# A change to a kernel

A Trainium2 kernel in raw Bass. Each change is traced through the code before it is run; then its result is given, and at the end why.

## The inputs

From the reference program:

~~~python
D_MODEL = 1024
BATCH = 1
SEQ = 256
DEPTH = 2
GRID_W = 64
CTX_LEN = 256
ROPE_BASE = 10000.0
EPS = 1e-6
N_MOD = 6
N_EVEN = (DEPTH + 1) // 2
N_ODD = DEPTH // 2
ATTN_BLK = 128
CONV_W = 4
CONV_PAD = (2, 1)
MLA_HEADS = 8
MLA_NOPE = 64
MLA_ROPE = 32
MLA_QK = MLA_NOPE + MLA_ROPE
MLA_V = 64
MLA_Q_RANK = 384
MLA_KV_RANK = 256
LRU_WIDTH = 512
LRU_BLOCKS = 8
LRU_BLOCK_DIM = LRU_WIDTH // LRU_BLOCKS
LRU_C = 8.0
AB_IN = MLA_Q_RANK + MLA_KV_RANK + MLA_ROPE + 2 * LRU_WIDTH
AB_OUT = MLA_HEADS * MLA_V + LRU_WIDTH
SWA_HEADS = 8
SWA_KV_HEADS = 2
SWA_HD = 64
WINDOW = 128
SSD_HEADS = 8
SSD_HD = 64
SSD_INNER = SSD_HEADS * SSD_HD
SSD_STATE = 128
SSD_GROUPS = 2
SSD_CHUNK = 128
SSD_CONV_DIM = SSD_INNER + 2 * SSD_GROUPS * SSD_STATE
CD_IN = SWA_HEADS * SWA_HD + 2 * SWA_KV_HEADS * SWA_HD + SSD_INNER + SSD_CONV_DIM + 2 * SSD_HEADS
CD_OUT = SWA_HEADS * SWA_HD + SSD_INNER
N_EXPERTS = 32
N_GROUPS = 4
EXPERTS_PER_GROUP = N_EXPERTS // N_GROUPS
TOP_K = 2
~~~

The reference program's inputs, by name, type and shape:

~~~text
x: float32 [1, 256, 1024]
c: float32 [1, 1024]
ctx: float32 [1, 256, 1024]
c_ctx: float32 [1024]
ada_w: float32 [2, 1024, 6144]
ada_b: float32 [2, 6144]
norm1_g: float32 [2, 1024]
norm2_g: float32 [2, 1024]
ab_w_in: float32 [1, 1024, 1696]
ab_w_out: float32 [1, 1024, 1024]
mla_q_norm_g: float32 [1, 384]
mla_w_q_up: float32 [1, 384, 768]
mla_kv_norm_g: float32 [1, 256]
mla_w_kv_up: float32 [1, 256, 1024]
mla_q_head_g: float32 [1, 96]
mla_k_head_g: float32 [1, 96]
lru_conv_w: float32 [1, 4, 512]
lru_conv_b: float32 [1, 512]
lru_w_a: float32 [1, 2, 8, 64, 64]
lru_b_a: float32 [1, 2, 512]
lru_w_x: float32 [1, 2, 8, 64, 64]
lru_b_x: float32 [1, 2, 512]
lru_lambda: float32 [1, 2, 512]
cd_w_in: float32 [1, 1024, 2320]
cd_w_out: float32 [1, 1024, 1024]
swa_q_head_g: float32 [1, 64]
swa_k_head_g: float32 [1, 64]
swa_sink: float32 [1, 8]
ssd_conv_w: float32 [1, 4, 1024]
ssd_conv_b: float32 [1, 1024]
ssd_a_log: float32 [1, 2, 8]
ssd_dt_bias: float32 [1, 2, 8]
ssd_d: float32 [1, 2, 8]
ssd_norm_g: float32 [1, 512]
router_w: float32 [1024, 32]
router_b: float32 [32]
moe_w_gate: float32 [2, 32, 1024, 512]
moe_w_up: float32 [2, 32, 1024, 512]
moe_w_down: float32 [2, 32, 512, 1024]
~~~

## The kernel

This version passes the check below. Parts that the changes do not touch are left out, as marked.

~~~python
import numpy as np
from contextlib import ExitStack
import concourse.bass as bass
from concourse import mybir
F32 = mybir.dt.float32
I32 = mybir.dt.int32
U32 = mybir.dt.uint32
ALU = mybir.AluOpType
ACT = mybir.ActivationFunctionType
AX = mybir.AxisListType
P = 128
D = 1024
KC = D // P
SEQ = 256
NT = 4
LT = SEQ // P
# ... lines 17 to 19 left out
BANK = 512
QR, KVR, RP = 384, 256, 32
NH, NOPE, QK, VD = 8, 64, 96, 64
# ... lines 23 to 27 left out
NE, NG, EPG, TOPK, DE = 32, 4, 8, 2, 512
MB = 32
MAXB = [(n * TOPK) // MB + NE for n in (2 * SEQ, SEQ)]
CB = P // MB
# ... lines 32 to 36 left out
        self.engine, self.sem, self.n = engine, sem, 0
    def step(self, ins):
        self.n += 1
        ins.then_inc(self.sem, 1)
        self.engine.wait_ge(self.sem, self.n)
# ... lines 42 to 46 left out
def cut(region, offset, *dims):
    n = int(np.prod(dims))
    flat = region[:, offset:offset + n]
    if len(dims) == 1:
        return flat
    names = "abcd"[:len(dims)]
    spec = f"p ({' '.join(names)}) -> p {' '.join(names)}"
    return flat.rearrange(spec, **{k: v for k, v in zip(names[1:], dims[1:])})
class Core:
    def __init__(self, nc, ctx, ins, outs):
# ... lines 57 to 63 left out
        self.ht_flat = sb("ht", NT * D)
        self.scr = sb("scratch", 15360)
        self.x = cut(self.x_flat, 0, NT, D)
        self.h = cut(self.h_flat, 0, NT, D)
        self.ht = cut(self.ht_flat, 0, KC, T)
        self.ident = sb("ident", P)
# ... lines 70 to 75 left out
        self.ps = [ctx.enter_context(nc.psum_tensor(f"bank{b}", [P, BANK], F32)) for b in range(8)]
        self.mod = nc.dram_tensor("mod", [2, 2 * NMOD * D], F32).ap()
        self.sorted_out = nc.dram_tensor("sorted_out", [(MAXB[0] + 1) * MB, D], F32).ap()
        self.act_chain = Chain(nc.scalar, self.sem("act_chain"))
        self.dve_chain = Chain(nc.vector, self.sem("dve_chain"))
        self.pool_chain = Chain(nc.gpsimd, self.sem("pool_chain"))
        self.stage_sems = []
    def sem(self, name):
        self.n_sem += 1
        handle = self.nc.alloc_semaphore(name=f"{name}_{self.n_sem}")
        self.stage_sems.append(handle)
        return handle
# ... lines 88 to 91 left out
    def bank(self, b, *dims):
        return cut(self.ps[b], 0, *dims)
    def hold_clock(self, out, n):
        width = out.shape[1] // P
        for _ in range(n):
            self.nc.tensor.matmul(out.rearrange("p (a f) -> p a f", f=P), self.ident[:],
                                  self.ident[:].unsqueeze(1).to_broadcast([P, width, P]), start=True, stop=True, skip_group_check=True)
class Modulation:
# ... lines 100 to 116 left out
        step, v = self.c.dve_chain.step, self.c.nc.vector
# ... lines 118 to 121 left out
    def load_weights(self, engine, a, done):
        layer, ch = self.chunks[a]
        w = self.c.i["ada_w"].rearrange("l (p k) m -> p l k m", k=KC)[:, layer]
        engine.dma_start(self.ring[a % len(self.ring)], w[:, :, ch * BANK:(ch + 1) * BANK]).then_inc(done, 16)
    def load_half_slot(self, engine, a, done):
        layer, ch = self.chunks[a]
        slot, half = ch // 2, a % 2
# ... lines 129 to 133 left out
        w, half = self.half_slot(a), a % 2
# ... lines 135 to 144 left out
    def load_tables(self, engine, done):
        i, Q = self.c.i, self.Q
        for q in range(Q):
# ... lines 148 to 152 left out
            for pair in range(len(self.scales) // 2):
                layer, ch = self.chunks[self.scales[2 * pair]]
                src = i[f"norm{ch // 6 + 1}_g"][layer].rearrange("(ch q n) -> q ch n", q=Q, n=P)[q]
                engine.dma_start(self.rows_of(self.gain, q, 2 * pair, 2 * pair + 2), src.partition_broadcast(2)).then_inc(done, 16)
    def product(self, a, bank, part=0):
# ... lines 158 to 163 left out
    def finish(self, a, bank, done, part=0):
        v = self.c.nc.vector
        row = self.bias[:, a * P:(a + 1) * P]
        last = v.tensor_tensor(row, self.c.ps[bank][:, part * P:part * P + P], row, ALU.add)
# ... lines 168 to 179 left out
def first_stage(c, md, first_chunk, other_chunks):
# ... lines 181 to 198 left out
    streams = [(c.ident[:], i["ident"]), (c.x[:, 0:LT, :], i["x"].rearrange("b (t p) d -> p (b t) d", p=P)),
# ... lines 200 to 204 left out
        c.sem(x) for x in ("ada_product", "ada_rows_copied", "ada_rows_turned", "shift_columns", "scale_columns"))
# ... lines 206 to 208 left out
    rows = cut(c.ring[0], 0, md.n, P)
    eps_set, means, roots, scaled, turned = (c.sem(x) for x in ("eps_set", "square_means", "roots_ready", "rows_scaled", "x_turned"))
# ... lines 211 to 221 left out
    with nc.Block() as block:
        @block.sync
        def _(sp):
            sp.dma_start(cond[:, 0, :], i["c"].rearrange("b (p k) -> p (b k)", k=KC)).then_inc(cond_in, 16)
            sp.dma_start(cond[:, 1, :], i["c_ctx"].rearrange("(p k) -> p k", k=KC)).then_inc(cond_in, 16)
            for a in range(md.n):
                md.load_half_slot(sp, a, w_in[a])
            sp.wait_ge(rows_t, 1)
            first_chunk(sp)
            other_chunks(sp)
        @block.scalar
        def _(act):
            for dst, src in streams + vectors:
                act.dma_start(dst, src).then_inc(loaded, 16)
            act.wait_ge(cond_in, 32)
            nc.scalar.activation(md.silu[:, :, :], cond[:, :, :], ACT.Silu).then_inc(cond_ready, 1)
            act.wait_ge(eps_set, 1)
            nc.scalar.activation(c.stat[:, NT + 1:NT + 2], eps, ACT.Sqrt)
            act.wait_ge(loaded, n_setup)
            for s in range(2):
                for t in range(s * LT, (s + 1) * LT):
                    nc.scalar.activation(c.h[:, t, :], c.x[:, t, :], ACT.Square, scale=D ** -0.5, accum_out=ss[:, t:t + 1]).then_inc(means, 1)
                act.wait_ge(means, (s + 1) * LT)
                of_stream = ss[:, s * LT:(s + 1) * LT]
                nc.scalar.activation(of_stream, of_stream, ACT.Sqrt, bias=eps).then_inc(roots, 1)
            act.wait_ge(shift_ready, 1)
            act.wait_ge(scale_ready, 2)
            for s in range(2):
                for b in (0, 2):
                    act.wait_ge(turned, turned_count(s, b))
                    for k in (2 * b, 2 * b + 1):
                        nc.scalar.activation(c.ht[:, k, s * W:(s + 1) * W], c.bank(4 * (1 - s) + b, 2, W)[:, k % 2, :], ACT.Identity,
                                             bias=modcol[:, s, 0, k:k + 1], scale=modcol[:, s, 1, k:k + 1])
        @block.tensor
        def _(pe):
# ... lines 257 to 260 left out
            def turn_rows(a):
                pe.wait_ge(rows_out, a + 1)
                nc.tensor.matmul(c.ps[2][:, a * P:(a + 1) * P], rows[:, a, :], c.ident[:], start=True, stop=True,
                                 skip_group_check=True).then_inc(rows_turned, 1)
# ... lines 265 to 330 left out
def mod_row(c, stream, layer, slot, n=1):
    at = (layer * NMOD + slot) * D
    return c.mod[stream, at:at + n * D].partition_broadcast(P)
# ... lines 334 to 338 left out
    nc, step = c.nc, c.dve_chain.step
# ... lines 340 to 342 left out
    nc, step = c.nc, c.dve_chain.step
# ... lines 344 to 356 left out
def conv_channels(c, dst, src, m, w_cols, b_col, width, streams=2):
    nc, step = c.nc, c.dve_chain.step
# ... lines 359 to 367 left out
    nc, step = c.nc, c.dve_chain.step
# ... lines 369 to 378 left out
    nc, step = c.nc, c.dve_chain.step
# ... lines 380 to 407 left out
        self.sp = [c.scr[:, 15272 + 8 * j:15280 + 8 * j] for j in range(3)]
# ... lines 409 to 422 left out
def project_lru_stage(c, m, w_in, md, ada_in):
    nc, i = c.nc, c.i
    S = c.sem
    cb = c.cols_ab
    NB = 4
# ... lines 428 to 441 left out
        S(x) for x in ("log_a_ready", "tanh_ready", "a_ready", "root_in_ready", "root_ready", "lru_gate_gelu"))
# ... lines 443 to 451 left out
    with nc.Block() as block:
        @block.sync
        def _(sp):
            for d in range(2):
                for g, name in enumerate(("lru_w_a", "lru_w_x")):
                    for half in range(2):
                        src = i[name][0, d].rearrange("(j two) r q -> two r j q", two=2)[half]
                        at = 64 * (half ^ g)
                        sp.dma_start(m.wg[64 * half:64 * half + 64, d, :, at:at + 64], src).then_inc(gates_in, 16)
            sp.wait_ge(product, 4)
            load_chunk(c, sp, i["ab_w_in"], w_in, CHUNKS_AB, 3)
            sp.wait_ge(cleared, 16 * len(parts))
            sp.dma_start(m.wq, i["mla_w_q_up"].rearrange("o (k p) n -> p (o k) n", p=P)).then_inc(up_in, 16)
            sp.dma_start(m.wkv, i["mla_w_kv_up"].rearrange("o (k p) n -> p (o k) n", p=P)).then_inc(up_in, 16)
            sp.wait_ge(product, 8)
            md.load_weights(sp, 0, ada_in[0])
            sp.wait_ge(scaled_in, 1)
            md.load_weights(sp, 1, ada_in[1])
        @block.gpsimd
        def _(pool):
            zero_pads(c, m.xrp, 4)
            pool.sem_inc(pads, 1)
            none, rows = c.scr[:, 10144:10144 + D], c.sorted_out.shape[0]
            nc.gpsimd.memset(none, 0.0).then_inc(zeros, 1)
            pool.wait_ge(zeros, 1)
            for r in parts:
                n = min(P, rows - r)
                pool.dma_start(c.sorted_out[r:r + n, :], none[0:n, :]).then_inc(cleared, 16)
            pool.wait_ge(cleared, 16 * len(parts))
        @block.tensor
        def _(pe):
# ... lines 483 to 498 left out
            def gates(n):
# ... lines 500 to 502 left out
                for g in range(2):
                    for half in range(2):
                        rows, to = slice(64 * half, 64 * half + 64), slice(64 * (half ^ g), 64 * (half ^ g) + 64)
# ... lines 506 to 520 left out
        def _(act):
# ... lines 522 to 528 left out
            for n in range(8):
# ... lines 530 to 537 left out
                if n % 2:
                    t = n // 2
                    act.wait_ge(out_v, t + 1)
                    rows = c.ps[(4 + t) % NB][:, 0:QR]
# ... lines 542 to 561 left out
            for t in range(NT):
                u = by_vector[-1] + 1 + t
                copy_out(u)
                latent, turned = (c.ps[u % NB][:, 0:KVR], c.ps[u % NB][:, KVR:KVR + RP])
# ... lines 566 to 635 left out
def mla_stage(c, m, md, ada_in, used, next_chunks):
    nc, i = c.nc, c.i
    S = c.sem
    lat_mean, lat_root, lat_norm, lat_turned, cq_t, ckv_t = (
        S(x) for x in ("latent_mean", "latent_root", "latent_normed", "latent_turned", "cq_turned_copied", "ckv_turned_copied"))
    up_squared, gains_set = S("up_squared"), S("gain_columns_set")
    up, up_out, mean_r, root_r, head_ready, head_turned, head_copied = (
        S(x) for x in ("up_product", "up_copied", "head_mean", "head_root", "head_ready", "head_turned", "head_t_copied"))
    query_turned = S("query_latent_turned")
    small_in, preset, tables_in, columns = S("mla_small_in"), S("mod_tables_preset"), S("mod_tables_in"), S("cond_columns")
# ... lines 646 to 649 left out
    rows = [w.rearrange("p (h f) -> p h f", h=NH) for w in m.work]
# ... lines 651 to 663 left out
        def _(sp):
            sp.dma_start(m.qg, row_bcast(i["mla_q_head_g"])).then_inc(small_in, 16)
            sp.dma_start(m.kg, row_bcast(i["mla_k_head_g"])).then_inc(small_in, 16)
            sp.dma_start(m.rope_flat, i["rope_ab"]).then_inc(small_in, 16)
            for j, name in enumerate(("mla_q_head_g", "mla_k_head_g")):
                col = i[name].rearrange("o (f one) -> (o f) one", one=1)
                sp.dma_start(m.gain_cols[0:NOPE, 2 * j:2 * j + 1], col[0:NOPE]).then_inc(small_in, 16)
                sp.dma_start(m.gain_cols[0:QK, 2 * j + 1:2 * j + 2], col).then_inc(small_in, 16)
            for a in range(2, md.n):
                if a >= R:
                    sp.wait_ge(ada_product, a - R + 1)
                md.load_weights(sp, a, ada_in[a % R])
            for load, freed in zip(next_chunks, (md.n - 3, md.n - 2, md.n)):
                sp.wait_ge(ada_product, freed)
                load(sp)
        @block.gpsimd
        def _(pool):
            for j in range(2):
                nc.gpsimd.memset(m.gain_cols[NOPE:QK, 2 * j:2 * j + 1], 1.0).then_inc(gains_set, 1)
                pool.wait_ge(gains_set, j + 1)
            md.preset_tables(preset)
            pool.wait_ge(preset, 2)
            md.load_tables(pool, tables_in)
            nc.clear_and_free_semaphores(used)
# ... lines 688 to 845 left out
def attention_stage(c, units, q_of, k_of, v_of, scale, dst_t, p, pt, sink=None, mask=None, sp_work=None, sp_end=None, md=None, out=None, store_rows=None, ada_in=None, freed=None, norm=None):
# ... lines 847 to 849 left out
    scored, masked, nmax_r, exp_r, p_ready, turned, pt_ready, product, out_r = (
        c.sem(x) for x in ("scored", "masked", "negative_max", "exp_done", "probs_ready", "probs_turned", "probs_t_copied", "pv_product", "attn_copied"))
# ... lines 852 to 868 left out
    with nc.Block() as block:
        @block.sync
        def _(sp):
            if store_rows:
                store_rows(sp)
            if out:
                out.load_gates(sp)
            load_tables(c, moe, sp)
            if md:
                R = len(md.ring)
                sp.wait_ge(ada_product, 1)
                md.load_weights(sp, R, ada_in[0])
            if sp_work:
                sp_work(sp)
            if freed:
                products, load = freed
                sp.wait_ge(out_product, products)
                load(sp)
            if md:
                for a in range(R + 1, md.n):
                    sp.wait_ge(ada_product, a - R + 1)
                    md.load_weights(sp, a, ada_in[a % R])
                sp.wait_ge(ada_done, md.n)
                md.store(sp, stored)
                if sp_end:
                    sp_end(sp)
                sp.wait_ge(stored, 16 * md.Q * len(md.segments))
        @block.gpsimd
        def _(pool):
            if md:
                md.preset_tables(preset)
                pool.wait_ge(preset, 2)
                md.load_tables(pool, tables_in)
# ... lines 902 to 989 left out
        def _(dve):
            step = c.dve_chain.step
            def maximum(u):
                h, t, k0 = units[u]
                dve.wait_ge(scored, u + 1)
# ... lines 995 to 1020 left out
            for u in range(n):
# ... lines 1022 to 1034 left out
                if u % 2:
# ... lines 1036 to 1040 left out
                    if j in out_after:
                        if out_before(j) == 0:
                            dve.wait_ge(out.gate_in, 16 * len(out.streams))
# ... lines 1044 to 1048 left out
RING = 3
YB = 4
class Output:
    def __init__(self, c, layer, tiles, after, left, wo, halves, gates_at, tmps_at, wo_in):
        self.c, self.layer, self.wo, self.halves, self.wo_in = c, layer, wo, halves, wo_in
        self.units = [(t, q) for t in tiles for q in range(2)]
        self.after, self.left = after, left
        self.gate_in = c.sem("out_gate_in")
        self.streams = sorted({t // LT for t in tiles})
        self.gates = [c.scr[:, gates_at + s * D:gates_at + (s + 1) * D] for s in self.streams]
        self.tmps = [c.scr[:, at:at + BANK] for at in tmps_at]
    def load_gates(self, engine):
        for s in self.streams:
            engine.dma_start(self.gates[s], mod_row(self.c, s, self.layer, 2)).then_inc(self.gate_in, 16)
# ... lines 1063 to 1068 left out
    def add(self, u, bank, tmp):
        (t, q), c, v = self.units[u], self.c, self.c.nc.vector
        cols = slice(q * BANK, (q + 1) * BANK)
        c.dve_chain.step(v.tensor_tensor(tmp, c.ps[bank][:], self.gates[t // LT][:, cols], ALU.mult))
        return v.tensor_tensor(c.x[:, t, cols], c.x[:, t, cols], tmp, ALU.add)
class MoE:
    def __init__(self, c, layer):
# ... lines 1076 to 1089 stand in the diff
        self.rw = cut(c.scr, 0, KC, NE)
        self.rb = c.scr[:, 256:288]
        self.count = c.scr[:, 288:320]
        self.before = cut(c.scr, 320, 2, P)
# ... lines 1094 to 1110 left out
        self.prior, self.spare = c.scr[:, 1960:1992], c.scr[:, 1992:2024]
        self.nb_col, self.key_col, self.prior_col, self.e_col, self.place_col, self.back_col = (c.scr[:, j:j + 1] for j in range(1950, 1956))
        self.modcol = cut(c.scr, 3024 if layer else 1868, 2, 2, KC)
        self.stack = c.scr[:, 1900:1932]
        self.steps = c.scr[:, 1932:1932 + nt * P // MB]
# ... lines 1116 to 1122 stand in the diff
            self.pick = cut(c.scr, 128, nt, MB)
            self.w_wide, self.match = (c.scr[:, at:at + TOPK * nt * P] for at in (1216, 1728))
            self.spread, self.gated, self.gate_rows = (c.scr[:, at:at + D // CB] for at in (2240, 2496, 2752))
            self.slot_col = c.scr[:, 3008:3009]
            self.cur, self.cur_first = (cut(c.scr, at, 2, nt) for at in (3012, 3016))
            self.sum_banks = [[c.ps[4 + 2 * t + half] for half in range(2)] for t in range(nt)]
# ... lines 1129 to 1133 left out
        self.xt = cut(c.scr, 576, KC, MB)
# ... lines 1135 to 1140 left out
        self.spare_down = {RING + a: (place, c.sem(f"spare_down_in{a}")) for a, place in enumerate(places[:1 + layer])}
        self.semaphores += [done for _, done in self.spare_down.values()]
        self.pair = cut(c.scr, 4096, NT, 2, D)
        self.gate = [c.ht[:, 0:4, s * LT * P:(s + 1) * LT * P] for s in range(2)]
def output_front_stage(c, m, tiles, ahead, out, sp_work):
    nc, nt = c.nc, m.nt
    S = c.sem
    product, taken = S("out_product"), S("out_added")
    means, roots, scaled, turned, ht_ready, ht_odd, h_ready = (
        S(x) for x in ("square_means", "roots_ready", "rows_scaled", "x_turned", "ht_ready", "ht_odd", "h_ready"))
    part_logits, part_copied, logits, scored, chosen, ranked, stacked = (
# ... lines 1152 to 1158 stand in the diff
        ahead_rows, ahead_col, places = c.ps[4][:, 0:NE], c.ps[5][0:NE, 0:1], c.bank(6, 3, NE)
    streams = range(nt // LT)
    last_stream = nt // LT - 1
    ss, rest = m.sum_sq, [t for t in tiles if t >= ahead]
    W = LT * P
    left_units = [out.units[u] for u, _ in out.left]
# ... lines 1165 to 1170 stand in the diff
            sp_work(sp)
            sp.wait_ge(product, left)
            load_matrix(c, m, sp, 1, 1, "moe_w_gate")
            if m.layer == 0:
# ... lines 1175 to 1198 stand in the diff
                if t >= first_tile:
                    act.wait_ge(taken, 2 * (t - first_tile) + 2)
# ... lines 1201 to 1203 left out
            def evict(s, banks):
                for b in banks:
                    act.wait_ge(turned, 4 * s + b + 1)
# ... lines 1207 to 1210 left out
            act.wait_ge(m.cols_in, 16 * len(streams))
# ... lines 1212 to 1217 left out
            for s in streams:
                act.wait_ge(part_logits, s + 1)
# ... lines 1220 to 1225 stand in the diff
                s = t // LT
                pe.wait_ge(scaled, t + 1)
                for b in range(4):
                    if s > 0 and t % LT == 0:
                        pe.wait_ge(ht_ready, 4 * (s - 1) + b + 1)
                    for k in (2 * b, 2 * b + 1):
                        last = nc.tensor.transpose(c.bank(4 + b, 2, LT, P)[:, k % 2, t % LT, :], c.h[:, t, k::KC], c.ident[:])
                    if t % LT == LT - 1:
                        last.then_inc(turned, 1)
            def part_product(s):
# ... lines 1236 to 1240 left out
                for i in range(KC // CB):
                    for q in range(CB):
                        k = q * (KC // CB) + i
# ... lines 1244 to 1249 stand in the diff
                    for ready in range(min(LT, first_tile)):
# ... lines 1251 to 1255 left out
            pe.wait_ge(m.small_in, 64)
# ... lines 1257 to 1261 left out
            c.hold_clock(c.ps[3][:], 1)
            part_product(last_stream)
            pe.wait_ge(stacked, 1)
            for s in streams:
                pe.wait_ge(part_copied, s + 1)
# ... lines 1267 to 1284 stand in the diff
                last = nc.tensor.matmul(rank[:, t + 1:nt + 1, :], every, m.oh[:, t:t + 1, :].to_broadcast([P, nt - t, NE]),
                                        start=False, stop=t == nt - 1)
            last.then_inc(ranked, 1)
            if m.summed:
                pe.wait_ge(weights_ready, 1)
                for k in range(TOPK):
# ... lines 1291 to 1302 stand in the diff
                last.then_inc(gathered, 1)
            pe.wait_ge(placed, 1)
            nc.tensor.matmul(places, m.before[0:NE, 1, :], m.sums[0:NE, :, :], start=True, stop=True).then_inc(sums_ready, 1)
            if early < nt:
                gather_rows(c, m, m.pick_0, range(early, nt)).then_inc(gathered, 1)
# ... lines 1308 to 1315 stand in the diff
        def _(dve):
# ... lines 1317 to 1324 left out
            v.tensor_reduce(m.stack, c.ident[:].rearrange("p (q e) -> p e q", e=MB), AX.X, ALU.add).then_inc(stacked, 1)
            dve.wait_ge(m.small_in, 64)
# ... lines 1327 to 1348 left out
            dve.wait_ge(out.gate_in, 16 * len(streams))
# ... lines 1350 to 1356 left out
            dve.wait_ge(m.cols_in, 16 * len(streams))
            for b in (1, 3):
                dve.wait_ge(turned, 4 * last_stream + b + 1)
# ... lines 1360 to 1363 left out
            dve.wait_ge(scored, 1)
# ... lines 1365 to 1420 left out
            if early == nt:
                dve.wait_ge(gathered, 1)
                turn_gathered(c, m).then_inc(first_turned, 1)
# ... lines 1424 to 1434 left out
def load_matrix(c, m, sp, e, j, name):
    at = slice(e, e + 1) if isinstance(e, int) else bass.ds(e, 1)
    if name == "moe_w_down":
        dst, src, done = m.down[j], c.i[name].rearrange("l e (p k) n -> l p e (k n)", k=DE // P), m.down_in[j]
    else:
        dst, src, done = m.gu[j][:, int(name == "moe_w_up")], c.i[name].rearrange("l e (p k) n -> l p e (k n)", k=KC), m.gu_in[j]
    sp.dma_start(dst.rearrange("p k n -> p (k n)"), src[m.layer][:, at, :].rearrange("p e n -> p (e n)")).then_inc(done, 16)
def load_half(c, m, sp, e, j, name, half, done):
    at = slice(e, e + 1) if isinstance(e, int) else bass.ds(e, 1)
    dst, k = (m.down[j], DE // P) if name == "moe_w_down" else (m.gu[j][:, int(name == "moe_w_up")], KC)
    n = dst.shape[2]
    src = c.i[name].rearrange("l e (p k) n -> l p e (k n)", k=k)[m.layer][:, at, half * k // 2 * n:(half + 1) * k // 2 * n]
    sp.dma_start(dst[:, half * k // 2:(half + 1) * k // 2, :].rearrange("p k n -> p (k n)"), src.rearrange("p e n -> p (e n)")).then_inc(done, 16)
# ... lines 1448 to 1453 left out
    for half in range(2):
# ... lines 1455 to 1460 left out
def load_gate_up(c, m, sp, e, j):
    load_matrix(c, m, sp, e, j, "moe_w_gate")
    load_matrix(c, m, sp, e, j, "moe_w_up")
# ... lines 1464 to 1472 stand in the diff
        sp.dma_start(m.modcol[:, s], c.mod[s, at:at + 2 * D].rearrange("(a p k) -> p a k", a=2, k=KC)).then_inc(m.cols_in, 16)
    load_router(c, m, sp)
    if m.summed:
        for q in range(CB):
            at = (m.layer * NMOD + 5) * D + q * (D // CB)
            sp.dma_start(m.gate_rows[MB * q:MB * q + MB, :], c.mod[0, at:at + D // CB].partition_broadcast(MB)).then_inc(m.gate_in, 16)
def load_router(c, m, sp):
    sp.dma_start(m.rw, c.i["router_w"].rearrange("(p k) e -> p k e", k=KC)).then_inc(m.small_in, 16)
    sp.dma_start(m.rb, c.i["router_b"].partition_broadcast(P)).then_inc(m.small_in, 16)
# ... lines 1482 to 1495 stand in the diff
                                c.bank(2, 16, NE)[:, 0:nt, :], ALU.mult, ALU.add))
    step(v.tensor_tensor(m.pairs, m.chosen, m.rank[:, 0:nt, :].unsqueeze(1).to_broadcast([P, TOPK, nt, NE]), ALU.mult))
    step(v.tensor_reduce(m.cur, m.pairs, AX.X, ALU.add))
    if m.summed:
# ... lines 1500 to 1502 left out
def experts_stage(c, m, used=()):
    nc, nt = c.nc, m.nt
    S = c.sem
    gathered, xt_ready, gu_first, gu_product, silu_r, hm_ready, hmt_ready, y_product, y_copied = (
        S(x) for x in ("rows_gathered", "rows_turned", "gate_up_first_half", "gate_up_product", "silu_ready", "hidden_ready", "hidden_turned",
                       "down_product", "block_out_copied"))
# ... lines 1509 to 1513 left out
    FQ, DQ = DE // CB, D // CB
# ... lines 1515 to 1520 left out
    with nc.Block() as block:
        @block.sync
        def _(sp):
            spare = range(RING, RING + len(m.spare_down))
# ... lines 1525 to 1561 left out
            for s in range(nt // LT):
                sp.dma_start(m.gate[s], mod_row(c, s, m.layer, 5).rearrange("p (k n) -> p k n", n=LT * P)).then_inc(m.gate_in, 16)
        if used:
            @block.gpsimd
            def _(pool):
                nc.clear_and_free_semaphores(list(used))
        @block.tensor
        def _(pe):
            def gather():
                gather_rows(c, m, m.pick, range(nt)).then_inc(gathered, 1)
# ... lines 1572 to 1578 stand in the diff
                    down_loads = rounds * 16
                place_0, place_last = (isinstance(e, int) and e == at for at in (0, NE - 1))
                first = 0 if place_0 else bound(pe, e, 0, last_block - 1)
                end = m.first_end if place_0 else bound(pe, e + 1, 1, last_block)
                gu_loads = rounds * 32 + 32 if j or isinstance(rounds, int) and rounds == 0 else rounds * 32 + 64
                gu_waits = [(w, 32) for w in m.last_gu_in] if place_last else [(m.gu_in[j], gu_loads), None]
                down_waits = [(w, 16) for w in m.last_down_in] if place_last else [(down_in, down_loads), None]
# ... lines 1586 to 1653 left out
        def _(dve):
# ... lines 1655 to 1661 left out
            def pick(n):
# ... lines 1663 to 1683 left out
def experts_sum_stage(c, m, out):
    nc, nt = c.nc, m.nt
    S = c.sem
    gathered, xt_ready, gu_first, gu_product, silu_r, hm_ready, hmt_ready, y_product = (
        S(x) for x in ("rows_gathered", "rows_turned", "gate_up_first_half", "gate_up_product", "silu_ready", "hidden_ready", "hidden_turned", "down_product"))
# ... lines 1689 to 1694 left out
    FQ, DQ = DE // CB, D // CB
# ... lines 1696 to 1701 left out
    with nc.Block() as block:
        @block.sync
        def _(sp):
            spare = range(RING, RING + len(m.spare_down))
# ... lines 1706 to 1750 left out
        def _(pe):
            def gather():
                gather_rows(c, m, m.pick, range(nt)).then_inc(gathered, 1)
# ... lines 1754 to 1759 left out
            def add_block(n, stop, slots=False):
# ... lines 1761 to 1764 left out
                for turn in range(2):
                    if turn:
                        pe.wait_ge(half_added, n)
                    for q in range(CB):
                        t = (q + turn) % 2
                        last = nc.tensor.matmul(m.sum_banks[t][q // 2][:, q % 2 * DQ:(q % 2 + 1) * DQ], m.spread[MB * q:MB * q + MB, t * P:(t + 1) * P],
                                                m.gated[MB * q:MB * q + MB, :], start=False, stop=stop and turn == 1, skip_group_check=True)
                    last.then_inc(added if turn else half_added, 1)
# ... lines 1773 to 1779 stand in the diff
                    down_loads = rounds * 16
# ... lines 1781 to 1783 left out
                gu_loads = rounds * 32 + 32 if j or isinstance(rounds, int) and rounds == 0 else rounds * 32 + 64
                gu_waits = [(w, 32) for w in m.last_gu_in] if place_last else [(m.gu_in[j], gu_loads), None]
                down_waits = [(w, 16) for w in m.last_down_in] if place_last else [(down_in, down_loads), None]
# ... lines 1787 to 1825 left out
        def _(act):
            act.wait_ge(slots_known, 1)
            nc.scalar.activation(m.w_wide, c.ps[3][:], ACT.Copy).then_inc(weights_wide, 1)
            n = total(act)
            with act.Fori(0, n) as b:
                act.wait_ge(gu_product, b + 1)
                nc.scalar.activation(m.sg, c.ps[1][:, 0:FQ], ACT.Silu).then_inc(silu_r, 1)
            act.wait_ge(added, n + 1)
            for t in range(nt):
                nc.scalar.activation(c.x[:, t, BANK:D], m.sum_banks[t][1][:], ACT.Copy).then_inc(copied[t], 1)
        @block.vector
        def _(dve):
# ... lines 1838 to 1845 left out
            def pick(n):
# ... lines 1847 to 1849 left out
                v.tensor_tensor(m.pick, m.hit[:, 0], m.hit[:, 1], ALU.add).then_inc(picked, 1)
# ... lines 1851 to 1916 left out
        self.sp = [cut(c.scr, o + 128 + 64 * j, NT, 2 * SH) for j in range(3)]
# ... lines 1918 to 1940 left out
def combine_project_ssd_stage(c, mo, m, prefetch, w_in, load_wo, used):
    nc, i = c.nc, c.i
    S = c.sem
    QUERY, XBC, GATE = 4, 6, 14
    TILE_ORDER = (0, 1, QUERY, 2, 3, QUERY + 1)
    tiles, streams = range(NT), range(NT // LT)
# ... lines 1947 to 1950 left out
    cols_in, eps_set, means, roots, scaled, turned, act_evicted, dve_evicted = (
        S(x) for x in ("mod_columns_in", "eps_set", "square_means", "roots_ready", "rows_scaled", "x_turned", "ht_even", "ht_odd"))
# ... lines 1953 to 1958 left out
        S(x) for x in ("xs_turned", "xs_copied", "cumulated", "cb_product", "cb_masked", "row_broadcast", "exponent_ready", "decay_ready",
                       "mixer_ready", "pair_done", "y_done"))
    y_mean, y_root, y_sq, consts = S("y_mean"), S("y_root"), S("y_squares"), S("ones_set")
    kb_ready, to_end_ready, xdt_end, b_turned, b_copied, state_product, state_out, c_ready = (
        S(x) for x in ("kb_ready", "decay_to_end", "inputs_to_end", "b_turned", "b_copied", "state_product", "state_copied", "c_scaled"))
# ... lines 1964 to 1966 left out
        S(x) for x in ("head_mean", "head_root", "head_ready", "head_turned", "head_t_copied", "queries_copied"))
# ... lines 1968 to 2000 left out
        def _(sp):
            row = (mo.layer + 1) * NMOD * D
            for s in streams:
                sp.dma_start(modcol[:, s], c.mod[s, row:row + 2 * D].rearrange("(a p k) -> p a k", a=2, k=KC)).then_inc(cols_in, 16)
            for t in tiles:
                sp.wait_ge(gathered[t], 32)
            prefetch(sp)
            sp.dma_start(m.bias, i["ssd_dt_bias"].rearrange("o d h -> o (d h)")[0].partition_broadcast(P)).then_inc(steps_in, 16)
            sp.dma_start(m.alog, i["ssd_a_log"].rearrange("o d h -> o (d h)")[0].partition_broadcast(P)).then_inc(steps_in, 16)
            loads = [(m.tri, i["tri"].rearrange("p (a b) -> p a b", a=4)), (m.far, i["far"].rearrange("p (a b) -> p a b", a=2)),
                     (m.d2_flat, i["ssd_d"].rearrange("o d h -> o (d h)")[0].partition_broadcast(P)),
                     (m.qg, row_bcast(i["swa_q_head_g"])), (m.kg, row_bcast(i["swa_k_head_g"])), (m.rope_flat, i["rope_cd"]),
                     (m.sink, row_bcast(i["swa_sink"]))]
            sp.wait_ge(added, NT)
            for dst, src in loads:
                sp.dma_start(dst, src).then_inc(side, 16)
            sp.wait_ge(product, done(QUERY - 1))
            load_cd_chunk(c, sp, w_in, 3)
            sp.wait_ge(product, XBC)
            load_cd_chunk(c, sp, w_in, 4)
            sp.wait_ge(side, SMALL)
            sp.wait_ge(product, GATE + 4)
            load_wo(sp)
        @block.gpsimd
        def _(pool):
            for t in tiles:
                for k in range(TOPK):
                    pool.indirect_dma_start(mo.pair[:, t, k, :], None, c.sorted_out,
                                            bass.IndirectOffsetOnAxis(ap=c.slot[:, k * NT + t:k * NT + t + 1], axis=0)
                                            ).then_inc(gathered[t], 16)
            pool.wait_ge(added, LT)
            zero_pads(c, m.xbp, 8)
            pool.sem_inc(pads, 1)
            nc.gpsimd.memset(m.ones, 1.0).then_inc(consts, 1)
            nc.gpsimd.memset(m.eps, EPS).then_inc(consts, 1)
            nc.clear_and_free_semaphores(used)
            for n in range(NS):
                h, d = head_of(n)
                pool.wait_ge(e_exp, n + 1)
                nc.gpsimd.tensor_tensor(m.e[n % 6][:, LT, :], m.e[n % 6][:, LT, :], m.u[:, 6 + h // (SH // 2), 0:SEQ], ALU.mult).then_inc(c_ready, 1)
# ... lines 2041 to 2460 left out
def program(nc, ins, outs):
    with ExitStack() as ctx:
# ... lines 2463 to 2467 left out
        last = Modulation(c, [(1, 2, Modulation.CH)], [(c.ring[0], j * KC * BANK) for j in (0, 2, 1)],
                          c.ring[1][:, 8192:9984], c.ring[1][:, 9984:10240])
        everyone = range(NT)
        mo = MoE(c, 0)
# ... lines 2472 to 2481 left out
        used = c.done_semaphores([*mo.semaphores, *late_in])
# ... lines 2483 to 2487 left out
        after = {NH // 2 * (u // 2 + 1) + 2 + u % 2: (u, range(KC)) for u in range(2 * (NT - 1))}
        out = Output(c, 0, everyone, after, [(u, range(KC)) for u in range(2 * (NT - 1), 2 * NT)], m.wo, (m.attn_t, m.gr), 9120, (1344, 3072), wo_in)
        units = [(h, t, 0 if t < LT else LT) for t in everyone for h in range(NH)]
        attention_stage(c, units, lambda h, t: m.qt[0:QK, h, t * P:(t + 1) * P], lambda h: m.kt[0:QK, h, :],
# ... lines 2492 to 2498 stand in the diff
        experts_stage(c, mo, used)
# ... lines 2500 to 2503 left out
        done_moe, mo = mo, MoE(c, 1)
# ... lines 2505 to 2508 left out
        combine_project_ssd_stage(c, done_moe, m, first_chunks, w_in, load_wo, c.done_semaphores([*w_in, wo_in, *mo.semaphores]))
# ... lines 2510 to 2515 left out
        after = {0: (2, scan_half), 1: (3, scan_half), 2: (0, scan_half), 3: (1, scan_half), 5: (0, attn_half), 6: (1, attn_half)}
# ... lines 2517 to 2520 left out
        attention_stage(c, units, lambda h, t: m.qt[half_of(h), h // 2, t * P:(t + 1) * P], lambda h: m.kt[half_of(h), h // (NH // KVH), :],
                        lambda h, k: m.kv[:, k, KVH * HD + h // (NH // KVH) * HD:KVH * HD + (h // (NH // KVH) + 1) * HD],
                        HD ** -0.5, m.attn_t, m.p, m.pt, sink=m.sink, mask=lambda t: (1 - t, m.far[:, t, :]), sp_work=loads, out=out,
# ... lines 2524 to 2530 stand in the diff
INPUTS = ["x", "c", "ctx", "c_ctx", "ada_w", "ada_b", "norm1_g", "norm2_g", "ab_w_in", "ab_w_out", "mla_q_norm_g",
# ... lines 2532 to 2534 left out
          "router_w", "router_b", "moe_w_gate", "moe_w_up", "moe_w_down"]
# ... lines 2536 to 2566 left out
~~~

## The check

Each version is built for the chip and then run in the instruction-level simulator with its race detector on. The run must end, and the outputs must be finite and agree with the reference within bounds. A version can fail by a data race, a semaphore race, a deadlock, NaN or inf, wrong values, a read of memory that it has not written, or a refusal by the build. The simulator fills memory that was never written with NaN and refuses most reads of bytes that still belong to an earlier tile.

## Change 1, to the kernel above

~~~diff
--- before.py
+++ after.py
@@ -1076,14 +1076,13 @@
         self.layer = layer
         self.nt = nt = NT if layer == 0 else LT
         self.small_in = c.sem("router_in")
-        self.rows_in = c.sem("mod_rows_in")
         self.gate_in = c.sem("expert_gate_in")
         self.cols_in = c.sem("mod_columns_in")
         self.sum_sq, self.eps, self.loaded = c.stat[:, 40:44], c.stat[:, 44:45], c.stat[:, 45:46]
         self.gu_in = [c.sem(f"gate_up_in{j}") for j in range(RING)]
         self.down_in = [c.sem(f"down_in{j}") for j in range(RING)]
         self.last_gu_in, self.last_down_in = ([c.sem(f"last_{name}_{half}_in") for half in ("first", "second")] for name in ("gate_up", "down"))
-        self.semaphores = [self.small_in, self.rows_in, self.gate_in, self.cols_in, *self.gu_in, *self.down_in, *self.last_gu_in, *self.last_down_in]
+        self.semaphores = [self.small_in, self.gate_in, self.cols_in, *self.gu_in, *self.down_in, *self.last_gu_in, *self.last_down_in]
         slots = (c.ring[0], c.ring[1], c.scr[:, 3072:])
         self.gu = [cut(s, 0, 2, KC, DE) for s in slots]
         self.down = [cut(s, 2 * KC * DE, DE // P, D) for s in slots]
@@ -1116,7 +1115,6 @@
         self.part = c.scr[:, 2448:2448 + T]
         self.pairs = cut(c.scr, 2448, 2, nt, NE)
         self.over = cut(c.scr, 2448, NE, nt * P // MB)
-        self.rows = [cut(c.scr, 15360 - 2 * D * (nt // LT - s), 2, D) for s in range(nt // LT)]
         self.summed = layer == 1
         if self.summed:
             self.hit = cut(c.scr, 0, 2, nt, MB)
@@ -1152,7 +1150,7 @@
         S(x) for x in ("part_logits", "part_copied", "router_logits", "router_scores", "experts_chosen", "ranks", "ident_stacked"))
     compared, load_ranks, placed, sums_ready = (S(x) for x in ("loads_compared", "load_ranks", "experts_placed", "places_summed"))
     weights_ready, picked, gathered, bounds_out = (S(x) for x in ("row_weights_ready", "first_rows_picked", "first_rows_gathered", "bounds_written"))
-    early, first_turned = nt - nt // 4, S("first_rows_turned")
+    early, first_turned, rows_back = nt - nt // 4, S("first_rows_turned"), S("rows_turned_back")
     if m.summed:
         ahead_rows, ahead_col, places = c.ps[1][:, P:P + NE], c.ps[1][0:NE, P + 64:P + 65], c.bank(1, 3, NE)
     else:
@@ -1165,6 +1163,10 @@
     last_tile, first_tile, left = nt - 1, left_units[0][0], len(out.left)
     def spread(ap, n):
         return ap.unsqueeze(len(ap.shape)).to_broadcast([*ap.shape, n])
+    def back_banks(t):
+        if m.summed:
+            return ((6, 7), (2, 3))[t]
+        return (4, 5) if t % LT == 0 else (6, 7)
     with nc.Block() as block:
         @block.sync
         def _(sp):
@@ -1175,24 +1177,12 @@
                 load_matrix(c, m, sp, 1, 1, "moe_w_up")
                 sp.wait_ge(taken, left)
                 load_gate_up(c, m, sp, 2, 2)
-                sp.wait_ge(h_ready, LT)
             else:
                 sp.wait_ge(taken, left)
-            load_half(c, m, sp, 2, 2, "moe_w_down", 0, m.down_in[2])
+                load_matrix(c, m, sp, 2, 2, "moe_w_down")
             sp.wait_ge(part_logits, len(streams))
+            sp.wait_ge(rows_back, nt)
             load_spare_down(c, m, sp, RING)
-            sp.wait_ge(h_ready, nt)
-            load_half(c, m, sp, 2, 2, "moe_w_down", 1, m.down_in[2])
-        @block.gpsimd
-        def _(pool):
-            step = c.pool_chain.step
-            pool.wait_ge(m.rows_in, 16 * len(streams))
-            for t in tiles:
-                g = m.rows[t // LT]
-                pool.wait_ge(turned, 4 * (t // LT) + 4)
-                step(nc.gpsimd.tensor_tensor(c.h[:, t, :], c.h[:, t, :], g[:, 1, :], ALU.mult))
-                nc.gpsimd.tensor_tensor(c.h[:, t, :], c.h[:, t, :], g[:, 0, :], ALU.add).then_inc(h_ready, 1)
-            pool.wait_ge(h_ready, nt)
         @block.scalar
         def _(act):
             def root(t):
@@ -1220,6 +1210,11 @@
                 nc.scalar.activation(m.part[:, s * W:(s + 1) * W], c.ps[3 * s][:, 0:W], ACT.Copy).then_inc(part_copied, 1)
             act.wait_ge(logits, 1)
             nc.scalar.activation(m.sc[:, 0:nt, :], c.bank(1, 16, NE)[:, 0:nt, :], ACT.Sigmoid).then_inc(scored, 1)
+            for t in tiles:
+                act.wait_ge(rows_back, t + 1)
+                for half in range(2):
+                    last = nc.scalar.activation(c.h[:, t, half * BANK:(half + 1) * BANK], c.ps[back_banks(t)[half]][:], ACT.Copy)
+                last.then_inc(h_ready, 1)
         @block.tensor
         def _(pe):
             def turn(t):
@@ -1244,6 +1239,10 @@
                         last = nc.tensor.matmul(c.ps[3 * s][MB * q:MB * q + MB, 0:W], m.rw[:, k, :], c.ht[:, k, s * W:(s + 1) * W],
                                                 start=i == 0, stop=i == KC // CB - 1)
                 last.then_inc(part_logits, 1)
+            def begin_sums(t):
+                for half in range(2):
+                    nc.tensor.matmul(m.sum_banks[t][half][:], c.ident[:], c.x[:, t, half * BANK:(half + 1) * BANK], start=True, stop=False,
+                                     skip_group_check=True)
             for n, (t, q) in enumerate(left_units):
                 out.product(out.left[n][0], (n + 1) % 4, out.left[n][1]).then_inc(product, 1)
                 if n == (0 if last_stream else left - 1):
@@ -1267,18 +1266,18 @@
                 for t in range(s * LT, (s + 1) * LT):
                     last = nc.tensor.matmul(c.bank(1, 16, NE)[:, t, :], m.part[:, t * P:(t + 1) * P], m.stack, start=True, stop=True)
             last.then_inc(logits, 1)
+            for t in tiles:
+                if t >= LT:
+                    pe.wait_ge(h_ready, t - LT + 1)
+                for k in range(KC):
+                    last = nc.tensor.transpose(c.bank(back_banks(t)[k // 4], 4, P)[:, k % 4, :], c.ht[:, k, t * P:(t + 1) * P], c.ident[:])
+                last.then_inc(rows_back, 1)
             if m.summed:
-                for t in tiles:
-                    for half in range(2):
-                        nc.tensor.matmul(m.sum_banks[t][half][:], c.ident[:], c.x[:, t, half * BANK:(half + 1) * BANK], start=True, stop=False,
-                                         skip_group_check=True)
+                begin_sums(0)
+                pe.wait_ge(h_ready, 2)
             else:
-                pe.wait_ge(scored, 1)
-                c.hold_clock(c.ps[7][:], 6)
+                c.hold_clock(c.ps[0][:], 2)
             rank, prior, every = c.bank(2, 16, NE), m.before[:, 0, :], m.before[:, 1, :]
-            c.hold_clock(c.ps[0][:] if m.summed else c.ps[7][:], 4)
-            if m.summed:
-                c.hold_clock(c.ps[0][:, 0:2 * P], 1)
             pe.wait_ge(chosen, 1)
             nc.tensor.matmul(rank[:, 0:nt + 1, :], prior, m.oh_and_none, start=True, stop=False)
             for t in range(nt):
@@ -1291,12 +1290,12 @@
                     for t in tiles:
                         nc.tensor.matmul(c.bank(3, TOPK, nt, P)[:, k, t, :], c.wsel[:, k * NT + t:k * NT + t + 1].to_broadcast([P, P]), c.ident[:],
                                          start=True, stop=True)
-            spare = c.ps[1][:, 2 * P:4 * P] if m.summed else c.ps[7][:]
+            spare = c.ps[1][:, 2 * P:4 * P] if m.summed else c.ps[3][:]
             c.hold_clock(spare, 1 if m.summed else 2)
+            pe.wait_ge(h_ready, nt)
             pe.wait_ge(compared, 1)
             nc.tensor.matmul(ahead_rows, m.before[0:NE, 1, :], m.ahead[0:NE, :], start=True, stop=True)
             nc.tensor.matmul(ahead_col, m.ahead[0:NE, :], m.before[0:NE, 1, 0:1], start=True, stop=True).then_inc(load_ranks, 1)
-            pe.wait_ge(h_ready, nt)
             pe.wait_ge(picked, 1)
             last = gather_rows(c, m, m.pick_0, range(early))
             if early == nt:
@@ -1308,8 +1307,7 @@
             if early < nt:
                 c.hold_clock(spare[:, 0:2 * P], 1)
             else:
-                pe.wait_ge(first_turned, 1)
-                c.hold_clock(c.ps[0][:], 1)
+                begin_sums(1)
             pe.wait_ge(bounds_out, 1)
             m.first_end = pe.value_load(c.bound[0:1, 1:2], min_val=1, max_val=MAXB[m.layer])
         @block.vector
@@ -1464,9 +1462,6 @@
 def load_expert(c, m, sp, e, j):
     load_gate_up(c, m, sp, e, j)
     load_matrix(c, m, sp, e, j, "moe_w_down")
-def load_rows(c, m, sp):
-    for s in range(m.nt // LT):
-        sp.dma_start(m.rows[s].rearrange("p a b -> p (a b)"), mod_row(c, s, m.layer, 3, 2)).then_inc(m.rows_in, 16)
 def load_tables(c, m, sp):
     at = (m.layer * NMOD + 3) * D
     for s in range(m.nt // LT):
@@ -1482,14 +1477,14 @@
     sp.dma_start(m.count, c.i["count"]).then_inc(m.small_in, 16)
     sp.dma_start(m.before, c.i["before"].rearrange("p (a b) -> p a b", a=2)).then_inc(m.small_in, 16)
 def gather_rows(c, m, pick, tiles):
-    DQ = D // CB
     for t in tiles:
         for q in range(CB):
-            last = c.nc.tensor.matmul(c.ps[0][MB * q:MB * q + MB, 0:DQ], pick[:, t, :], c.h[:, t, q * DQ:(q + 1) * DQ],
+            last = c.nc.tensor.matmul(c.bank(0, KC, MB)[MB * q:MB * q + MB, :, :], pick[:, t, :],
+                                      c.h[:, t, :].rearrange("p (k d) -> p k d", k=KC)[:, :, q * MB:(q + 1) * MB],
                                       start=t == 0, stop=t == m.nt - 1)
     return last
 def turn_gathered(c, m):
-    return c.nc.vector.transpose(m.xt, c.bank(0, MB, KC).rearrange("p j k -> p k j"))
+    return c.nc.vector.transpose(m.xt, c.bank(0, KC, MB))
 def slots_of_rows(c, m):
     step, v, nt = c.dve_chain.step, c.nc.vector, m.nt
     step(v.scalar_tensor_tensor(m.rank[:, 0:nt, :], m.nb.unsqueeze(1).to_broadcast([P, nt, NE]), float(MB),
@@ -1572,7 +1567,7 @@
             def expert(e, j, rounds):
                 down, down_in = [m.down[j][:, k, :] for k in range(DE // P)], m.down_in[j]
                 if isinstance(rounds, int) and rounds == 0 or RING + j not in m.spare_down:
-                    down_loads = rounds * 16 + (32 if j == 2 else 16)
+                    down_loads = rounds * 16 + 16
                 elif isinstance(e, int) and e == RING + j:
                     (down, down_in), down_loads = m.spare_down[e], 32
                 else:
@@ -1773,7 +1768,7 @@
             def expert(e, j, rounds):
                 down, down_in = [m.down[j][:, k, :] for k in range(DE // P)], m.down_in[j]
                 if isinstance(rounds, int) and rounds == 0 or RING + j not in m.spare_down:
-                    down_loads = rounds * 16 + (32 if j == 2 else 16)
+                    down_loads = rounds * 16 + 16
                 elif isinstance(e, int) and e == RING + j:
                     (down, down_in), down_loads = m.spare_down[e], 32
                 else:
@@ -2492,7 +2487,7 @@
                         lambda h, k: m.v[:, k, h * VD:(h + 1) * VD], QK ** -0.5, m.attn_t, m.p, m.pt, sp_work=loads, sp_end=lambda sp: load_expert(c, mo, sp, 0, 0), md=last, out=out, store_rows=store_rows, ada_in=last_in,
                         norm=(mo, [(0, 2), (1, 4)], lambda t: c.h[:, t, :], len(units) - 3))
         def first_weights(sp):
-            load_rows(c, mo, sp)
+            load_matrix(c, mo, sp, 2, 2, "moe_w_down")
             load_matrix(c, mo, sp, 1, 1, "moe_w_down")
         used = c.done_semaphores([*mo.semaphores, wo_in, out.gate_in])
         output_front_stage(c, mo, everyone, 2, out, first_weights)
@@ -2524,7 +2519,6 @@
                         freed=(4, lambda sp: load_matrix(c, mo, sp, 1, 1, "moe_w_up")),
                         norm=(mo, [(0, 6)], lambda t: c.ht_flat[:, 3072:3072 + D], len(units) - 1))
         def first_weights(sp):
-            load_rows(c, mo, sp)
             load_matrix(c, mo, sp, 2, 2, "moe_w_up")
         output_front_stage(c, mo, range(LT), 1, out, first_weights)
         experts_sum_stage(c, mo, outs["out"])
~~~

### Trace

1. Hunks in order.
- `MoE.__init__`: `rows_in` and its entry in `semaphores` go; `self.rows` (scratch from 15360 - 2·D·(nt//LT - s)) goes.
- `output_front_stage` setup: new semaphore `rows_back`; new `back_banks(t)`: layer 1 (6,7) then (2,3); layer 0 (4,5) for even t, (6,7) for odd t.
- SP: the two halves of expert 2's down matrix become one `load_matrix`; `rows_back` is awaited before `load_spare_down`. The Pool block, which modulated `c.h`, is removed.
- ACT: copies `back_banks` into `c.h`, increments `h_ready`.
- PE: `begin_sums`; transposes of `c.ht` into `back_banks`; clock-holding matmuls move to `ps[0]` and `ps[3]`; the `h_ready` wait moves up; `first_turned` is no longer awaited.
- `load_rows` goes; `gather_rows` and `turn_gathered` change column order.
- `down_loads` becomes rounds·16 + 16, in both expert stages.
- Both `first_weights` drop `load_rows`; layer 0 loads expert 2's down there.

2. Column order of the new `c.h`. `turn` transposes `c.h[:, t, k::KC]`, so partition p of `c.ht[:, k, :]` is feature 8p+k. The way back puts `c.ht[:, k, t*P:(t+1)*P]` into `bank(back_banks(t)[k // 4], 4, P)[:, k % 4, :]`. Half 0 holds k=0..3, half 1 holds k=4..7, and ACT copies each to `half * BANK`. So `c.h[:, t, 128k+p]` is feature 8p+k. `gather_rows` views it as (k d) with d=128 and takes d in 32q..32q+31: for q=0, k=0 columns 0..31, for q=3, k=7 columns 992..1023. Output column 32k+j on partition 32q+slot is feature 8(32q+j)+k. The 32×32 block transpose gives `xt[32q+j, k, slot]`. The old code had column 8j+k of quarter q, feature 256q+8j+k, the same number, read through `p j k -> p k j`. Both feed the same `xt`; values agree.

3. Operands. The gather output is [32, 8, 32], 256 contiguous fp32 columns of bank 0, at quadrant start 32q. The moving operand is [128, 8, 32], steps 128 and 1. Each quadrant has its own group, `start=t == 0`, and the PSUM page of the Trainium skill clears bits per bank and quadrant, so the four interleaved groups do not disturb each other. The transposes are fp32 into fp32 PSUM, like those of `turn`. ACT reads a whole bank and writes SBUF. Legal.

4. Do the bank writes in the way back collide with readers? Layer 0, t=0 uses banks 4,5, where `turn` had placed rows for eviction to `c.ht` by ACT and DVE. Between these stand `part_product(last_stream)`, which reads all of `c.ht`, and `pe.wait_ge(part_copied, s + 1)`. The waits at the head of `part_product` are left out; `c.ht` must be complete for that product, so the evictions are over. t=1 uses 6,7. t=2 waits `h_ready` ≥ 1, so ACT has left 4,5; t=3 waits ≥ 2. Layer 1: t=0 on 6,7, t=1 on 2,3. Bank 2 last held an `out.product` result and bank 3 a clock hold; the turned rows of the last tile exist only after the adds on `x`, which read bank 2. No overlap.

5. Later PE writes. Layer 1: `begin_sums(0)` writes 4,5, not in `back_banks`. `pe.wait_ge(h_ready, 2)` precedes `rank` in bank 2 and the `wsel` products in bank 3. `begin_sums(1)` writes 6,7 after `h_ready` ≥ nt. For layer 1, early = 2 - 0 = nt, so its branch is taken; layer 0 has early = 3 and never calls it. Nothing else in this stage touches 6,7 afterwards, so the sums start from `c.x`. Layer 0: `ahead_rows` in 4, `ahead_col` in 5 and `places` in 6 all follow the moved `pe.wait_ge(h_ready, nt)`. Had that wait stayed below, bank 4 would clash with the copy of t=2; it was moved above.

6. Clock holds. Layer 0 writes `ps[0]` and later `ps[3]`, the part-logit banks `3 * s`; both were copied before `logits`, by the `part_copied` wait. Bank 0 is next written by the gather on the same engine.

7. Is `c.h` overwritten too early? ACT waits `rows_back` ≥ t+1. The PE page says matmuls complete in program order, so every `turn` that reads old `c.h` has ended. The two ACT copies share one increment on the second; ACT is strict FIFO by the same page, so `h_ready` covers both halves. The gather waits `h_ready` ≥ nt.

8. Is `c.ht` overwritten before it is turned back? `load_spare_down` has its place in a left-out line. SP now waits `rows_back` ≥ nt, incremented by the last transpose of each tile, so even a place inside `c.ht` is safe. `m.gate` is loaded in the next stage.

9. Expert 2's down. Slot 2 starts at 3072; gate and up take 2·8·512 = 8192, so down is 11264..15359. Layer 0's old rows were 11264..13311 and 13312..15359: exactly these bytes, written by SP at this very point. Output gates end at 9120+2048 = 11168, temporaries lie at 1344 and 3072. Layer 1: the old rows used 13312..15359 from `first_weights`, the first half of down used the rest after `taken`; the whole now comes after `taken`. Nothing earlier than before. The count: one DMA, 16, and rounds·16 + 16 at rounds 0 is 16. Spare branches keep 32, two halves.

10. Deadlock? ACT: `logits`, `scored`, then `rows_back` 1..nt. PE raises `logits`, then `rows_back`, waiting only on `h_ready` from earlier tiles. Layer 1 PE waits `h_ready` 2, satisfied before `chosen`. SP waits `rows_back`, which needs nothing SP issues after it. DVE follows `scored`. No cycle.

11. Removed waits. `first_turned` guarded only the clock hold on bank 0, which has gone. The next writer of bank 0 and reader of `xt` sit in the next Block. Does the Block boundary hold them? `first_stage` ends with ACT writes of `c.ht` carrying no increment that later stages use, so this kernel relies on the boundary for completion. `pool.wait_ge(h_ready, nt)` goes with its block; `rows_in` has no printed user left, nor have `m.rows` and `load_rows`.

12. Values: `c.ht` is already scaled and shifted from `modcol`, so the copied rows need no further modulation; the router reads the same `c.ht`.

13. Weighing: no fault was met. The riskiest new access is the write of `ahead_rows` and `places` into banks 4 to 6 beside ACT's copies, closed by the moved `pe.wait_ge(h_ready, nt)`; for `c.ht` it is `sp.wait_ge(rows_back, nt)`. What remains is the left-out lines. The forecast is a pass.

Verdict before the run: it passes the check (chance of passing: 87 in 100).

### Result

The version passed the check. It also gave the right result on a Trainium2 chip.

## Why change 1 passed

A near version failed with a data race:

~~~text
PsumBankConflict: PSUM bank conflict (core 0): Activation READ(bank7) and the earlier PE WRITE(bank7) both use PSUM bank 7, partitions 0-31, and nothing orders them: the earlier instruction is PE instruction #1480 and engine Activation is only synchronized with PE instructions through #1470.
Prior Instruction I-3499 :  PE Matmult out=[dt.float32@bank7_set:[[512, 128], [1, 512]]] in=[dt.float32@sb_ident_set:[[128, 128], [0, 4], [1, 128]], dt.float32@sb_ident_set:[[128, 128], [1, 128]]] start_tensor_calc=True stop_tensor_calc=True tile_size=(128, 128) tile_position=(0, 0) 
[cut]
~~~

From that version to this one (the hunks that bear on the fault; 3 others are left out):

~~~diff
--- before.py
+++ after.py
@@ -1268,16 +1274,9 @@
                 last.then_inc(rows_back, 1)
             if m.summed:
-                for t in tiles:
-                    pe.wait_ge(h_ready, t + 1)
-                    for half in range(2):
-                        nc.tensor.matmul(m.sum_banks[t][half][:], c.ident[:], c.x[:, t, half * BANK:(half + 1) * BANK], start=True, stop=False,
-                                         skip_group_check=True)
+                begin_sums(0)
+                pe.wait_ge(h_ready, 2)
             else:
-                pe.wait_ge(scored, 1)
-                c.hold_clock(c.ps[7][:], 6)
+                c.hold_clock(c.ps[0][:], 2)
             rank, prior, every = c.bank(2, 16, NE), m.before[:, 0, :], m.before[:, 1, :]
-            c.hold_clock(c.ps[0][:] if m.summed else c.ps[7][:], 4)
-            if m.summed:
-                c.hold_clock(c.ps[0][:, 0:2 * P], 1)
             pe.wait_ge(chosen, 1)
             nc.tensor.matmul(rank[:, 0:nt + 1, :], prior, m.oh_and_none, start=True, stop=False)
@@ -1292,10 +1291,10 @@
                         nc.tensor.matmul(c.bank(3, TOPK, nt, P)[:, k, t, :], c.wsel[:, k * NT + t:k * NT + t + 1].to_broadcast([P, P]), c.ident[:],
                                          start=True, stop=True)
-            spare = c.ps[1][:, 2 * P:4 * P] if m.summed else c.ps[7][:]
+            spare = c.ps[1][:, 2 * P:4 * P] if m.summed else c.ps[3][:]
             c.hold_clock(spare, 1 if m.summed else 2)
+            pe.wait_ge(h_ready, nt)
             pe.wait_ge(compared, 1)
             nc.tensor.matmul(ahead_rows, m.before[0:NE, 1, :], m.ahead[0:NE, :], start=True, stop=True)
             nc.tensor.matmul(ahead_col, m.ahead[0:NE, :], m.before[0:NE, 1, 0:1], start=True, stop=True).then_inc(load_ranks, 1)
-            pe.wait_ge(h_ready, nt)
             pe.wait_ge(picked, 1)
             last = gather_rows(c, m, m.pick_0, range(early))
~~~

The easiest place to break is PSUM during the turn back: ACT copies `back_banks(t)` into `c.h` while PE runs on.

For layer 0, tiles 1 and 3 use banks 6 and 7. The last `rows_back` releases the copy of tile 3, so PE must leave banks 6 and 7 alone until `h_ready` reaches 4.

The near version issued `c.hold_clock(c.ps[7][:], 6)` and then four more holds on bank 7, ten matmuls, with only `pe.wait_ge(scored, 1)` in front. ACT raises `scored` before its copies, so it orders none of them. The message shows ACT synchronised through PE #1470 and PE writing at #1480, `sb_ident` on both operands: a hold. The gap of ten fits these ten. The copy is likely tile 3's; the message does not name the tile.

Here the holds go to `c.ps[0]`, and the layer 0 `spare` to `c.ps[3]`, whose part logits were copied before `logits`. The moved `pe.wait_ge(h_ready, nt)` also keeps `ahead_rows` in bank 4 behind the copy of tile 2; the near order there was not run to a failure.

The deciding rule is the PSUM page's and the message's: two engines on one bank and quadrant need a semaphore between them. The kernel before the change held on bank 7 safely, because no ACT copy read it there.

The trace in hindsight. Steps 4 to 6 decided it: they follow each bank from the transposes to ACT's copy and on to the next PE writer. Step 6 clears banks 0 and 3 for the holds. Step 5 names the hazard at bank 4, but neither step says that holds left on bank 7 would have collided, which is the near version's failure.

One clause of step 4 is false: `part_product(last_stream)` reads `c.ht[:, k, s * W:(s + 1) * W]`, the last stream's columns only, not all of `c.ht`. The conclusion for banks 4 to 7 stands, because in layer 0 they last held that stream's rows, and `pe.wait_ge(ht_ready, 4 * (s - 1) + b + 1)` in `turn` covers the first stream's evictions. The recount agrees: down at 11264 to 15359, output gates ending at 11168, `early` 3 and 2, one load of 16.

Step 4 leans on left-out waits before `part_product`, step 8 on the unprinted place of the spare down matrix, and step 11 on inferred completion at the end of a Block. The pass settles these for the simulator; the separate chip run gave the right result.

To carry over. When PSUM banks gain a new reader on another engine, list every later matmul into them, clock-holding ones included, and find a wait on that reader's completion; a semaphore the reader raises before its read does not serve.
